# A change to a kernel

A Trainium2 kernel in raw Bass. Each change is traced through the code before it is run; then its result is given, and at the end why.

## The inputs

From the reference program:

~~~python
D_MODEL = 1024
BATCH = 1
SEQ = 256
DEPTH = 1
HEAD_DIM = 64
Q_BLOCK = 128
N_BRANCH = 4
BRANCH_WIDTH = 256
MOBA_HEADS = 4
MOBA_BLOCK = 256
MOBA_TOPK = 3
DIFF_HEADS = 4
DIFF_QK_DIM = 32
DIFF_V_DIM = 2 * DIFF_QK_DIM
SB_HEADS = 4
SWA_Q_HEADS = 4
SWA_KV_HEADS = 2
SWA_WINDOW = 128
REL_BUCKETS = 32
REL_MAX_DIST = 128
N_BIAS_HEADS = MOBA_HEADS + DIFF_HEADS + SWA_Q_HEADS
N_GROUPS = 4
EXPERTS_PER_GROUP = 8
N_EXPERTS = N_GROUPS * EXPERTS_PER_GROUP
EXPERT_TOPK = 2
D_EXPERT = 512
MOE_BLOCK = 128
NORM_EPS = 1e-6
MOBA_COLS = 3 * MOBA_HEADS * HEAD_DIM
DIFF_COLS = DIFF_HEADS * (4 * DIFF_QK_DIM + DIFF_V_DIM)
SB_COLS = 3 * SB_HEADS * HEAD_DIM
SWA_COLS = (SWA_Q_HEADS + 2 * SWA_KV_HEADS) * HEAD_DIM
IN_COLS = MOBA_COLS + DIFF_COLS + SB_COLS + SWA_COLS
kernel_name = "hybrid_gated_moba_diff_stickbreak_swa_hmoe"
_drawn_inputs = setup_inputs
def setup_inputs(seed: int = 0) -> dict:
    key = jax.random.key(seed)
    ks = jax.random.split(key, 24)
    def nrm(k, shape, scale):
        return jax.random.normal(k, shape, jnp.float32) * scale
    return {
        "x": nrm(ks[0], (BATCH, SEQ, D_MODEL), 1.0),
        "rel_bias": nrm(ks[1], (REL_BUCKETS, N_BIAS_HEADS), 0.5),
        "g_mix": 1.0 + nrm(ks[2], (DEPTH, D_MODEL), 0.02),
        "w_in": nrm(ks[3], (DEPTH, D_MODEL, IN_COLS), D_MODEL ** -0.5),
        "diff_lq1": nrm(ks[4], (DEPTH, DIFF_QK_DIM), 0.1),
        "diff_lk1": nrm(ks[5], (DEPTH, DIFF_QK_DIM), 0.1),
        "diff_lq2": nrm(ks[6], (DEPTH, DIFF_QK_DIM), 0.1),
        "diff_lk2": nrm(ks[7], (DEPTH, DIFF_QK_DIM), 0.1),
        "diff_subln": 1.0 + nrm(ks[8], (DEPTH, DIFF_V_DIM), 0.02),
        "swa_sinks": nrm(ks[9], (DEPTH, SWA_Q_HEADS), 1.0),
        "w_gate": nrm(ks[10], (DEPTH, N_BRANCH, D_MODEL, D_MODEL), D_MODEL ** -0.5),
        "w_br": nrm(ks[11], (DEPTH, N_BRANCH, BRANCH_WIDTH, D_MODEL), BRANCH_WIDTH ** -0.5),
        "w_o": nrm(ks[12], (DEPTH, D_MODEL, D_MODEL), D_MODEL ** -0.5),
        "g_ffn": 1.0 + nrm(ks[13], (DEPTH, D_MODEL), 0.02),
        "w_route_group": nrm(ks[14], (DEPTH, D_MODEL, N_GROUPS), D_MODEL ** -0.5),
        "b_route_group": nrm(ks[15], (DEPTH, N_GROUPS), 0.01),
        "w_route_expert": nrm(ks[16], (DEPTH, D_MODEL, N_EXPERTS), D_MODEL ** -0.5),
        "b_route_expert": nrm(ks[17], (DEPTH, N_EXPERTS), 0.01),
        "w1": nrm(ks[18], (DEPTH, N_EXPERTS, D_MODEL, D_EXPERT), D_MODEL ** -0.5),
        "w3": nrm(ks[19], (DEPTH, N_EXPERTS, D_MODEL, D_EXPERT), D_MODEL ** -0.5),
        "w2": nrm(ks[20], (DEPTH, N_EXPERTS, D_EXPERT, D_MODEL), D_EXPERT ** -0.5),
        "g_final": 1.0 + nrm(ks[21], (D_MODEL,), 0.02),
    }
def setup_inputs(seed=0):
    import zlib
    import numpy as np
    out = dict(_drawn_inputs(seed))
    spreads = {}
    factors = {'diff_subln': 9.782,
     'swa_sinks': 45.652,
     'b_route_group': 64.0,
     'b_route_expert': 4.767,
     'g_final': 7.523,
     'g_ffn': 3.242}
    for name, (base, spread) in spreads.items():
        noise = np.random.default_rng([zlib.crc32(name.encode()), seed]).standard_normal(out[name].shape)
        drawn = base * np.exp(spread * noise) if base else spread * noise
        out[name] = jnp.asarray(drawn.astype(out[name].dtype))
    for name, factor in factors.items():
        out[name] = (out[name] * factor).astype(out[name].dtype)
    return out
~~~

## The kernel

This version passes the check below. Parts that the changes do not touch are left out, as marked.

~~~python
from contextlib import ExitStack
import concourse.bass as bass
from concourse import mybir
F32 = mybir.dt.float32
F32R = mybir.dt.float32r
BF16 = mybir.dt.bfloat16
I32 = mybir.dt.int32
ALU = mybir.AluOpType
ACT = mybir.ActivationFunctionType
AX = mybir.AxisListType.X
P = 128
TOK = 256
NT = TOK // P
D = 1024
KD = D // P
HD = 64
EPS = 1e-6
BANK = 512
NEG = 1.0e30
C_ID, C_SLOT, C_IOTA = 0, 128, 192
C_GE, C_ONE, C_DIAG, C_W = 232, 360, 488, 872
CAP = 64
NG, EPG = 4, 8
NE = NG * EPG
DE = 512
CE = DE // P
PAIRS = NE // 2
BLOCKS = TOK // CAP
UNIT = 4096
RING, RING1 = 10, 5
EXPERT_SLOTS = (0, 8, 9, 1, 2, 3, 5, 4, 6, 7)
PAIR_UNITS = 6
PEEL = 2
STEP = 5
LOOPS = 2
LAST_PIECES = ((1, 0, 0, 0, 4), (1, 0, 0, 4, 8), (1, 2, 0, 0, 4), (1, 2, 0, 4, 8), (1, 4, 2, 0, 2), (1, 4, 2, 2, 4),
# ... lines 37 to 39 left out
PIECED = 2
LAST_COLS = (slice(0, BANK), slice(BANK, BANK + TOK), slice(BANK + TOK, D))
MAP = 3 * P
TILE_COLS = [(0, P), (P, MAP)]
A_, B_, C_BR, D_ = range(4)
QK = dict(Aq=0, Ak=2, Bq1=4, Bq2=5, Bk1=6, Bk2=7, Cq=8, Ck=10, Dq=12, Dk=14)
V_AT = [0, 256, 512, 768]
LAM_INIT = 0.2
LAST_ORDER = (0, 2, 1, 3)
# ... lines 49 to 61 left out
def hybrid_decoder_layer(nc, a, out):
# ... lines 63 to 72 left out
    with ExitStack() as ctx:
        at = [16512]
        def place(name, shape, dt=F32, offset=None):
            size = 2 if dt == BF16 else 4
            for n in shape[1:]:
                size *= n
            if offset is None:
                offset = at[0]
                at[0] += (size + 31) // 32 * 32
            return nc.alloc_sbuf_tensor_at(name, list(shape), dt, offset=offset)
        sem = lambda name: ctx.enter_context(nc.semaphore(name))
        bank = [ctx.enter_context(nc.psum_tensor(f"bank{i}", [P, BANK], F32)) for i in range(8)]
# ... lines 85 to 149 left out
        bmask = place("bmask", [12, MAP], offset=shared + 7168 + 64 + 1536)
        dvec = place("dvec", [12, MAP], offset=shared + 7168 + 64 + 3072)
        at[0] = ring_at + 4 * UNIT
        qk = place("qk", [P, 15, TOK])
        bias = place("bias", [P, 12, TOK])
        prob0 = place("prob0", [P, 2, MAP])
        prob = (prob0, prob1)
        assert at[0] <= ring_at + 3 * 4 * UNIT
# ... lines 158 to 187 left out
        dram_vec = nc.dram_tensor("dram_vec", (12, MAP), F32, kind="Internal").ap()
# ... lines 189 to 191 left out
        slot_no = cst[:, C_SLOT:C_SLOT + CAP]
        names = """cst small wr late scratch biasT hk tr1 dvec lamx lame proj projA projD scores sread norm probs
            maps logs ptps dd pt gate tanh pv oev bsq brms ob oTps oTs br mrg first_half bf x1 x2 squared
            half0 half1 scaled rs h2T hkh hkl total mTps mTh mTl hTh hTl high low wo h2ps lg_ps eg sums e2 asg
# ... lines 196 to 200 left out
        def split_count(xi, k):
            return 4 + 2 * (xi - 1) + k // 4 + 1 if xi else k // 2 + 1
        def parts(xi, piece):
            u = where[split[xi]]
            size = 4 if xi else 2
            ks = slice(size * piece, size * piece + size)
            cols = slice(BANK - TOK, BANK) if split[xi] == ("in", 5, 0) else slice(0, BANK)
            w = units[u % RING1][:].rearrange("p (k n) -> p k n", k=KD)
            return w[:, ks, cols], high[xi % 2][:, ks, cols], low[u % RING1][:, ks, cols]
        def part_free(eng, xi):
            if xi >= 2:
                kind, i, n = split[xi - 2]
                if kind == "in":
                    eng.wait_ge(s["proj"], ends[i])
                else:
                    eng.wait_ge(s["gate"], 4 * i + 2 * n + 2)
        def high_part(act, xi, piece):
            if xi == 0 and piece < 2:
                act.wait_ge(s["first_half"], 16)
            else:
                arrived(act, where[split[xi]])
            if split[xi] == ("in", 4, 0):
                act.wait_ge(s["queries"], 16 * 4)
            part_free(act, xi)
            w, hi, lo = parts(xi, piece)
            nc.scalar.activation(hi, w, ACT.Copy).then_inc(s["high"], 1)
        def low_part(eng, ops, xi, piece):
            eng.wait_ge(s["high"], split_count(xi, (4 if xi else 2) * piece))
            w, hi, lo = parts(xi, piece)
            ops.tensor_tensor(lo, w, hi.bitcast(F32), ALU.subtract).then_inc(s["low"], 1)
        def branch_parts(b):
            u = where[("br", b, 0)]
            k = u % RING1
            return u, units[k][:, 0:2 * D].rearrange("p (c n) -> p c n", c=2), br_high[k][:], br_low[k][:]
        def moe_sems(tag):
            ns = "P Pw gat xT A B sg hid hTp STp hT ST gs Y yh y0 y1 comb".split()
            return {n: sem(f"s_{tag}_{n}") for n in ns}
# ... lines 238 to 240 left out
        def arrived(eng, unit):
            eng.wait_ge(s_unit[unit % RING1], 16 * (unit // RING1 + 1))
        def slot_of(n):
            return EXPERT_SLOTS[n % RING]
        def unit_value(n, i=0):
            k = slot_of(n)
            first = EXPERT_SLOTS.index(k)
            return i * (16 * PAIR_UNITS * STEP // RING) + 16 * (slot_uses[k] + (n - first) // RING + 1)
        def free_of(n, i=0):
            p, r = divmod(n, PAIR_UNITS)
            p = i * STEP + p
            return ((main["A"], p + 1), (main["B"], p + 1), (main["Y"], 2 * p + 2))[r // 2]
        def expert_source(r, expert):
            w = (a["w1"], a["w3"], a["w2"])[r // 2]
            e = expert + r % 2
            rows = CE if r >= 4 else KD
            return w[0, bass.ds(e, 1)].rearrange("e (p k) n -> p (e k) n", p=P, k=rows)
        def unit_view(k, r):
            return units[k][:].rearrange("p (k n) -> p k n", k=(CE if r >= 4 else KD))
        def banked(first, cols):
            n = cols.start // BANK
            return bank[first + n][:, cols.start - n * BANK:cols.stop - n * BANK]
        def last_bank(piece):
            return banked(6, LAST_COLS[piece]) if piece < 2 else bank[5][:, 0:TOK]
        def turned_part(b, c):
            return bank[c][:, 0:TOK] if b == D_ else bank[7][:, c * TOK:(c + 1) * TOK]
        def halves_turned(b, c):
            return b + 1 + (c if b == D_ else 0)
        def branch_bank(b, j):
            return bank[(6, 7, 2, 3)[j] if b == D_ else 6 + j % 2]
        block = ctx.enter_context(nc.Block())
        @block.sync
        def _(sp):
# ... lines 274 to 277 left out
            def router_loads():
                sp.dma_start(gffn[:], a["g_ffn"][0].rearrange("(p k) -> p k", k=KD)).then_inc(s["wr"], 16)
                sp.dma_start(wr[:, :, 0:NG], a["w_route_group"][0].rearrange("(p k) n -> p k n", k=KD)).then_inc(s["wr"], 16)
                sp.dma_start(wr[:, :, NG:], a["w_route_expert"][0].rearrange("(p k) n -> p k n", k=KD)).then_inc(s["wr"], 16)
                sp.dma_start(rbias[:, 0:NG], a["b_route_group"][0].partition_broadcast(P)).then_inc(s["wr"], 16)
                sp.dma_start(rbias[:, NG:], a["b_route_expert"][0].partition_broadcast(P)).then_inc(s["wr"], 16)
            def small_loads():
                sp.dma_start(relb[:], a["rel_bias"]).then_inc(s["small"], 16)
                sp.dma_start(onehot[:], a["bucket_onehot"]).then_inc(s["small"], 16)
                sp.dma_start(bmask[:], a["bias_mask"]).then_inc(s["small"], 16)
                for i, n in enumerate(("diff_lq1", "diff_lk1", "diff_lq2", "diff_lk2")):
                    sp.dma_start(lqk[:, i // 2, i % 2, :], a[n][0].partition_broadcast(P)).then_inc(s["small"], 16)
                sp.dma_start(sub[:], a["diff_subln"][0].partition_broadcast(P)).then_inc(s["small"], 16)
                sp.dma_start(sinks[:], a["swa_sinks"][0].partition_broadcast(P)).then_inc(s["small"], 16)
                sp.dma_start(cst[:, C_GE:], a["constants"][:, C_GE:]).then_inc(s["tri"], 16)
            def released(u):
                kind, i, n = stream[u]
                if kind == "in":
                    sp.wait_ge(s["proj"], ends[i])
                elif kind == "gate":
                    sp.wait_ge(s["gate"], 4 * i + 2 * n + 2)
                elif kind == "br":
                    sp.wait_ge(s["br"], 4 * i + 4)
                else:
                    sp.wait_ge(s["wo"], 2 + 2 * i)
            w_in = a["w_in"][0].rearrange("(p k) n -> p k n", k=KD)
            w_o = a["w_o"][0].rearrange("(p k) n -> p k n", k=KD)
            for u, (kind, i, n) in enumerate(stream):
# ... lines 306 to 308 left out
                if kind == "in":
# ... lines 310 to 312 left out
                    if i == 4:
                        for place_of, head in enumerate((0, 2, 1, 3)):
                            to = dst[:, :, TOK + place_of * HD:TOK + (place_of + 1) * HD]
                            head_cols = src[:, :, TOK + head * HD:TOK + (head + 1) * HD]
                            sp.dma_start(to, head_cols).then_inc(s["queries"], 16)
                        src, dst = src[:, :, 0:TOK], dst[:, :, 0:TOK]
# ... lines 319 to 335 left out
            def load_expert_unit(n, i=0, loop=False):
# ... lines 337 to 346 left out
                else:
                    sp.wait_ge(*free_of(n - RING, i))
                p, r = divmod(n, PAIR_UNITS)
                sp.dma_start(unit_view(slot_of(n), r), expert_source(r, (i * STEP + p) * 2)).then_inc(s_unit[slot_of(n)], 16)
            head = 2 * PAIR_UNITS
            for n in range(RING):
                load_expert_unit(n)
            for half in range(2):
                for n in (RING, RING + 1):
                    if half == 0:
                        sp.wait_ge(s["half_up"], 1)
                    else:
                        sp.wait_ge(*free_of(n - RING))
                    part = (slice(None), slice(2 * half, 2 * half + 2), slice(None))
                    r = n % PAIR_UNITS
                    dst, src = unit_view(slot_of(n), r)[part], expert_source(r, 2)[part]
                    sp.dma_start(dst, src).then_inc(s_unit[slot_of(n)] if half else s["early"], 16)
            assert head == RING + 2
            span = STEP * PAIR_UNITS
            with sp.Fori(0, LOOPS) as i:
                for n in range(head, head + span):
                    load_expert_unit(n, i, loop=True)
            count = PAIRS * PAIR_UNITS
            for n in range(head + LOOPS * span, count - PIECED * PAIR_UNITS):
                load_expert_unit(n)
            sp.wait_ge(s["pos"], 1)
            sp.dma_start(gfin[:], a["g_final"].partition_broadcast(P)).then_inc(s["late"], 16)
            for i, (before_last, r, n_half, k0, k1) in enumerate(LAST_PIECES):
                cols = slice(None) if n_half == 2 else slice(n_half * BANK, (n_half + 1) * BANK)
                n0 = count - (before_last + 1) * PAIR_UNITS + r
                for n in (n0, n0 + 1):
# ... lines 378 to 390 left out
            for t in range(NT):
                for n in range(2):
                    sp.wait_ge(*((s[("half0", "half1")[t]], 1) if n == 0 else (s["scaled"], t + 1)))
                    cols = slice(n * BANK, (n + 1) * BANK)
                    sp.dma_start(out[0, t * P:(t + 1) * P, cols], xg[:, t, cols]).then_inc(s["stored"], 16)
            sp.wait_ge(s["stored"], 16 * 2 * NT)
        @block.gpsimd
        def _(pool):
            pool.wait_ge(s["dvec"], 1)
            pool.dma_start(dram_vec, dvec[:]).then_inc(s["scratch"], 16)
            pool.wait_ge(s["scratch"], 16)
            pool.dma_start(bias[:], bass.AP(dram_vec.tensor, 0, [[1, P], [MAP, 12], [1, TOK]])).then_inc(s["biasT"], 16)
            for t in range(NT):
                for n in range(2):
# ... lines 405 to 412 left out
        def _(act):
            chain = [0]
            def link(ins):
                chain[0] += 1
                ins.then_inc(s["chain_a"], 1)
                act.wait_ge(s["chain_a"], chain[0])
            def root(n, src, scale, dst, done):
                act.wait_ge(s["sums"], n)
                nc.scalar.activation(dst, src, ACT.Sqrt, bias=eps, scale=scale).then_inc(done, 1)
# ... lines 422 to 428 left out
            def block_out(i):
                unit, col, kind, to, scale = blocks[i]
                src = bank[i % 8][:, 0:TOK]
                if kind in "TK":
                    return qk[:, to, :], src, scale
                if kind == "V":
                    return vv[:, to[1], V_AT[to[0]]:V_AT[to[0]] + 256], src, scale
                return vv[:, :, V_AT[3]:V_AT[3] + P], src.rearrange("p (t n) -> p t n", t=NT), scale
# ... lines 437 to 457 left out
            def exponentials(st):
                b, h = divmod(st, 4)
                par = st % 2
                pr = prob[par]
# ... lines 462 to 466 left out
                else:
                    act.wait_ge(s["sread"], st + 1)
                if b == C_BR:
                    link(nc.scalar.activation(pr[:, 1, :], pr[:, 0, :], ACT.Abs))
                    link(nc.scalar.activation(pr[:, 1, :], pr[:, 1, :], ACT.Exp, scale=-1.0))
                    return
                for mp in range(2 if b == B_ else 1):
                    for t, (c0, c1) in enumerate(TILE_COLS):
                        last = nc.scalar.activation(pr[:, mp, c0:c1], pr[:, mp, c0:c1], ACT.Exp, scale=-1.0,
                                                    bias=nm[:, par, mp, t:t + 1], accum_out=lsum[:, par, mp, t:t + 1])
                last.then_inc(s["maps"] if b == B_ else s["probs"], 1)
            def keys_on_rows(st):
                if st >= 1:
                    act.wait_ge(s["pv"], st)
                if st // 4 == C_BR:
                    act.wait_ge(s["dd"], st % 4 + 1)
                    nc.scalar.activation(pT[:], prob[st % 2][:, 0, :], ACT.Exp).then_inc(s["pt"], 1)
                else:
                    act.wait_ge(s["ptps"], st + 1)
                    nc.scalar.activation(pT[:], bank[2][:, 0:MAP], ACT.Copy).then_inc(s["pt"], 1)
            def turned_high(b, c=1):
                act.wait_ge(s["oTps"], halves_turned(b, c))
                if b >= 1:
                    act.wait_ge(s["br"], 4 * b)
                if b == D_:
                    nc.scalar.activation(oT_hi[:, c, :], turned_part(b, c), ACT.Copy).then_inc(s["oTh"], 1)
                else:
                    nc.scalar.activation(oT_hi[:].rearrange("p c t -> p (c t)"), bank[7][:], ACT.Copy).then_inc(s["oTh"], 1)
            exponentials(0)
            for st in range(16):
                b, h = divmod(st, 4)
                ahead = st + 1 if st < 15 else None
                keys_on_rows(st)
                if b == C_BR and h == 0:
                    turned_high(1)
                if ahead:
                    exponentials(ahead)
                if b in (B_, D_) and h == 0:
                    turned_high(b - 1)
                if ahead and ahead // 4 == C_BR:
                    l = prob[ahead % 2][:, 1, :]
                    nc.scalar.activation(l, l, ACT.Ln, bias=unit1).then_inc(s["logs"], 1)
# ... lines 509 to 516 left out
                if st == 15:
                    turned_high(D_, 0)
                n, t = divmod(h, 2)
                act.wait_ge(s["gate"], st + 1)
                if b >= 1:
# ... lines 522 to 532 left out
            for j in range(4):
                t, i = divmod(j, 2)
                act.wait_ge(s["mTps"], j + 1)
                nc.scalar.activation(hT_hi[:, 4 * i:4 * i + 4, t * P:(t + 1) * P],
                                     bank[j][:].rearrange("p (k t) -> p k t", k=4), ACT.Copy, scale=0.5).then_inc(s["mTh"], 1)
            link(nc.scalar.activation(warm, unit1, ACT.Sqrt))
            def second_part(t):
                act.wait_ge(s["hkl"], 2 * t + 1)
                nc.scalar.activation(hk_2[:, t, :, :], rest[:, t, :, :], ACT.Copy).then_inc(s["hkh"], 1)
# ... lines 542 to 573 left out
            def first_half_squared(done):
                for t in range(NT):
                    nc.scalar.activation(rest[:, t, 0:4, :], bank[2 * t][:].rearrange("p (k q) -> p k q", q=P), ACT.Square,
                                         accum_out=ss4[:, t, 0:1]).then_inc(done, 1)
# ... lines 578 to 614 left out
        def _(dve):
            chain = [0]
            def link(ins):
                chain[0] += 1
                ins.then_inc(s["chain_d"], 1)
                dve.wait_ge(s["chain_d"], chain[0])
            def squares(t, junk):
                nc.vector.tensor_tensor_reduce(out=junk, in0=x[:, t, :], in1=x[:, t, :], scale=1.0, scalar=0.0,
                                               op0=ALU.mult, op1=ALU.add, accum_out=ss[:, t:t + 1]).then_inc(s["sums"], 1)
            def normalise(t, n, done):
                dve.wait_ge(s["rms"], n)
                link(nc.vector.reciprocal(rs[:, t:t + 1], rs[:, t:t + 1]))
                nc.vector.tensor_scalar(hk[:, t, :, :], x[:, t, :].rearrange("p (q k) -> p k q", k=KD),
                                        rs[:, t:t + 1], None, ALU.mult).then_inc(done, 1)
# ... lines 629 to 645 left out
            dve.wait_ge(s["table"], 1)
            nc.vector.tensor_tensor(dvec[:], bank[7][0:12, 0:MAP], bmask[:], ALU.add).then_inc(s["dvec"], 1)
            dve.wait_ge(s["tri"], 16)
            nc.vector.tensor_scalar(before_bf[:], at_or_after, -1.0, 1.0, ALU.mult, ALU.add).then_inc(s["bf"], 1)
# ... lines 650 to 658 left out
            def block_out(i):
                unit, col, kind, to, scale = blocks[i]
                src = bank[i % 8][:, 0:TOK]
                if kind in "TK":
                    return qk[:, to, :], src, scale
                if kind == "V":
                    return vv[:, to[1], V_AT[to[0]]:V_AT[to[0]] + 256], src, scale
                return vv[:, :, V_AT[3]:V_AT[3] + P], src.rearrange("p (t n) -> p t n", t=NT), scale
# ... lines 667 to 675 left out
            def biased(par, mp, src, table):
                for t, (c0, c1) in enumerate(TILE_COLS):
                    keys = bias[:, table, 127::-1] if t == 0 else bias[:, table, 255::-1]
                    last = nc.vector.tensor_tensor_reduce(out=prob[par][:, mp, c0:c1], in0=src[:, c0:c1], in1=keys,
                                                          scale=1.0, scalar=4.0 * NEG, op0=ALU.add, op1=ALU.min,
                                                          accum_out=nm[:, par, mp, t:t + 1])
                return last
            def front(st):
                b, h = divmod(st, 4)
                par = st % 2
                dve.wait_ge(s["scores"], st + 1)
                if st >= 2:
                    dve.wait_ge(s["pt"], st - 1)
                if b == B_:
                    biased(par, 0, bank[0], 4 + h)
                    biased(par, 1, bank[1], 4 + h).then_inc(s["sread"], 1)
                elif b == C_BR:
                    nc.vector.tensor_tensor(prob[par][:, 0, :], bank[par][:, 0:MAP], cst[:, C_DIAG:C_DIAG + MAP],
                                            ALU.add).then_inc(s["sread"], 1)
                else:
                    biased(par, 0, bank[par], h if b == A_ else 8 + h).then_inc(s["sread"], 1)
                    if b == D_:
                        dve.wait_ge(s["sread"], st + 1)
                        nc.vector.tensor_scalar(nm[:, par, 0, :], nm[:, par, 0, :], nsink[:, h:h + 1], None,
                                                ALU.min).then_inc(s["norm"], 1)
            def difference(st):
# ... lines 702 to 705 left out
                link(nc.vector.tensor_scalar(lsum[:, par, 1, :], lsum[:, par, 1, :], neg_lam, None, ALU.mult))
                for t, (c0, c1) in enumerate(TILE_COLS):
                    link(nc.vector.tensor_scalar(pr[:, 1, c0:c1], pr[:, 1, c0:c1], lsum[:, par, 1, t:t + 1],
                                                 None, ALU.mult))
                for t, (c0, c1) in enumerate(TILE_COLS):
                    last = nc.vector.scalar_tensor_tensor(out=pr[:, 0, c0:c1], in0=pr[:, 0, c0:c1],
                                                          scalar=lsum[:, par, 0, t:t + 1], in1=pr[:, 1, c0:c1],
                                                          op0=ALU.mult, op1=ALU.add)
                last.then_inc(s["probs"], 1)
            def softplus(st):
                pr = prob[st % 2]
                dve.wait_ge(s["logs"], st % 4 + 1)
                nc.vector.scalar_tensor_tensor(out=pr[:, 1, :], in0=pr[:, 0, :], scalar=0.0, in1=pr[:, 1, :],
                                               op0=ALU.max, op1=ALU.add).then_inc(s["probs"], 1)
            def log_weights(st):
                pr = prob[st % 2]
                dve.wait_ge(s["ptps"], st + 1)
                nc.vector.tensor_tensor(pr[:, 0, :], pr[:, 0, :], bank[2][:, 0:MAP], ALU.subtract).then_inc(s["dd"], 1)
            def head_output(st):
                b, h = divmod(st, 4)
                par = st % 2
                if b in (A_, D_):
                    dve.wait_ge(s["probs"], st + 1)
                    if b == D_:
# ... lines 730 to 742 left out
            def head_squares_summed():
                dve.wait_ge(s["oev"], 8)
                sq = head_squares[:].rearrange("p c (g d) -> p (c g) d", d=HD)
                link(nc.vector.tensor_tensor(sq, heads, heads, ALU.mult))
                nc.vector.tensor_reduce(rms, sq, AX, ALU.add).then_inc(s["bsq"], 1)
            def head_norms_end():
                dve.wait_ge(s["brms"], 1)
                link(nc.vector.reciprocal(rms, rms))
                link(nc.vector.tensor_tensor(heads, heads, rms.unsqueeze(2).broadcast_to([P, 8, HD]), ALU.mult))
                nc.vector.tensor_tensor(heads, heads, sub[:].unsqueeze(1).broadcast_to([P, 8, HD]),
                                        ALU.mult).then_inc(s["ob"], 1)
            def turned(b, c=1):
                dve.wait_ge(s["oTh"], halves_turned(b, c))
                if b == D_:
                    nc.vector.tensor_tensor(oT_lo[:, c, :], turned_part(b, c), oT_hi[:, c, :].bitcast(F32),
                                            ALU.subtract).then_inc(s["oTs"], 1)
                else:
                    nc.vector.tensor_tensor(oT_lo[:].rearrange("p c t -> p (c t)"), bank[7][:],
                                            oT_hi[:].bitcast(F32).rearrange("p c t -> p (c t)"),
                                            ALU.subtract).then_inc(s["oTs"], 1)
            def merge(b, j):
                n, t = divmod(LAST_ORDER[j] if b == D_ else j, 2)
                cols = slice(n * BANK, (n + 1) * BANK)
                chunk = sig[:, t, cols]
                dve.wait_ge(s["br"], 4 * b + j + 1)
# ... lines 768 to 777 left out
            for st in range(16):
                b, h = divmod(st, 4)
                ahead = st + 1 if st < 15 else None
                if ahead:
                    front(ahead)
                if b == C_BR:
                    log_weights(st)
                if b >= 1 and h == 0:
# ... lines 786 to 795 left out
                if b >= 1 and st < 15:
                    merge(b - 1, h)
                if ahead and ahead // 4 == C_BR and ahead != 8:
                    softplus(ahead)
                if st == 7:
# ... lines 801 to 810 left out
            def merged_low(t):
                for i in range(2):
                    dve.wait_ge(s["mTh"], 2 * t + i + 1)
                    ks, rows = slice(4 * i, 4 * i + 4), slice(t * P, (t + 1) * P)
                    nc.vector.scalar_tensor_tensor(out=hT_lo[:, ks, rows], in0=bank[2 * t + i][:].rearrange("p (k t) -> p k t", k=4),
                                                   scalar=0.5, in1=hT_hi[:, ks, rows].bitcast(F32),
                                                   op0=ALU.mult, op1=ALU.subtract).then_inc(s["mTl"], 1)
            turned(D_, 1)
# ... lines 819 to 826 left out
            def add_product(t, n):
                dve.wait_ge(s["wo"], 2 * n + t + 1)
                cols = slice(n * BANK, (n + 1) * BANK)
                return nc.vector.tensor_tensor(x[:, t, cols], x[:, t, cols], bank[4 + 2 * t + n][:], ALU.add)
            for t in range(NT):
                link(add_product(t, 0))
            for t in range(NT):
                add_product(t, 1).then_inc(s["x1"], 1)
                for i in range(2):
# ... lines 836 to 838 left out
                    dve.wait_ge(s["h2ps"], 2 * t + i + 1)
                    ks = slice(4 * i, 4 * i + 4)
                    nc.vector.tensor_tensor(h2T[:, ks, t * P:(t + 1) * P], bank[2 * t + i][:].rearrange("p (k t) -> p k t", k=4),
                                            gffn[:, ks].unsqueeze(2).broadcast_to([P, 4, P]), ALU.mult).then_inc(s["h2T"], 1)
            V = nc.vector
# ... lines 844 to 846 left out
            R = NG + NE
# ... lines 848 to 885 left out
            def picks(z, p, pair, first=False):
                if not first:
                    dve.wait_ge(z["gat"], 2 * p)
                    dve.wait_ge(z["STp"], p)
                V.tensor_tensor(pick[:].rearrange("p t (g s) -> p t g s", g=2),
                                slot[:, :, bass.ds(2 * pair, 2)].unsqueeze(3).broadcast_to([P, NT, 2, CAP]),
                                slot_no.unsqueeze(1).unsqueeze(1).broadcast_to([P, NT, 2, CAP]),
                                ALU.is_equal).then_inc(z["P"], 1)
            def gates_of_pair(z, p, pair, first=False):
                if not first:
                    dve.wait_ge(z["STp"], p)
                V.tensor_copy(pair_gate[:], gate3[:, :, bass.ds(2 * pair, 2), :]).then_inc(z["Pw"], 1)
            def turned_picks(z, p, first=False, to=pickT):
                dve.wait_ge(z["STp"], p + 1)
                if not first:
                    dve.wait_ge(z["hid"], p)
                    if to is pickT:
                        dve.wait_ge(z["comb"], p)
                V.tensor_copy(to[:].rearrange("p t q -> p (t q)"), bank[6][:, 0:TOK]).then_inc(z["ST"], 1)
                V.tensor_tensor_reduce(out=gate_sum[:].rearrange("p t g c -> p (t g c)"), in0=bank[6][:, TOK:TOK + 12],
                                       in1=own_gate[:].rearrange("p t g c -> p (t g c)"), scale=1.0, scalar=0.0,
                                       op0=ALU.mult, op1=ALU.add, accum_out=slot_gate[:]).then_inc(z["gs"], 1)
            def gathered(z, p, first=False):
                for half in range(2):
                    dve.wait_ge(z["gat"], 2 * p + half + 1)
                    if not first:
                        dve.wait_ge(z["B"], p)
                    V.tensor_tensor(xT[:, 4 * half:4 * half + 4, :],
                                    bank[6 + half][:].rearrange("p (k q) -> p k q", k=4),
                                    gffn[:, 4 * half:4 * half + 4].unsqueeze(2).broadcast_to([P, 4, P]),
                                    ALU.mult).then_inc(z["xT"], 1)
            def hidden(z, p, first=False):
                dve.wait_ge(z["sg"], p + 1)
                dve.wait_ge(z["B"], p + 1)
                dve.wait_ge(z["gs"], p + 1)
                if not first:
                    dve.wait_ge(z["hTp"], p)
                V.scalar_tensor_tensor(out=hid[:], in0=sg[:], scalar=slot_gate[:], in1=bank[5][:],
                                       op0=ALU.mult, op1=ALU.mult).then_inc(z["hid"], 1)
            def outputs(z, p, first=False):
                if not first:
                    dve.wait_ge(z["comb"], p)
                for n in range(2):
                    dve.wait_ge(z["yh"], 2 * p + n + 1)
                    cols = slice(n * BANK, (n + 1) * BANK)
                    V.tensor_tensor(y_lo[:, cols], bank[6 + n][:], y_hi[:, cols].bitcast(F32),
                                    ALU.subtract).then_inc((z["y0"], z["y1"])[n], 1)
            def experts(p, first=False, last=False):
                gates_of_pair(main, p, p, first)
                turned_picks(main, p, first, last_pickT if last else pickT)
                if not last:
                    picks(main, p + 1, p + 1)
                hidden(main, p, first)
                if not last:
                    gathered(main, p + 1)
                    outputs(main, p, first)
# ... lines 942 to 969 left out
            def first_half_weighted(squared, done):
                for t in range(NT):
                    dve.wait_ge(squared, t + 1)
                    V.tensor_tensor(xg[:, t, 0:BANK], bank[2 * t][:], gfin[:, 0:BANK], ALU.mult).then_inc(done, 1)
# ... lines 974 to 1009 left out
        def _(pe):
            mm = nc.tensor.matmul
            pe.wait_ge(s["cst"], 32)
            for t in range(NT):
                pe.wait_ge(s["hk"], t + 1)
                for k in range(KD):
                    c = (k % 2) * TOK + t * P
                    last = nc.tensor.transpose(bank[4 + k // 2][:, c:c + P], hk[:, t, k, :], ident)
                    if t == NT - 1 and k % 2:
                        last.then_inc(s["tr1"], 1)
            def three(dst, a_hi, a_lo, b_hi, b_lo, first, last):
                mm(dst, a_hi, b_hi, start=first, stop=False)
                mm(dst, a_hi, b_lo, start=False, stop=False)
                return mm(dst, a_lo, b_hi, start=False, stop=last)
            def project(i, t, ks):
                u, col, kind, to, scale = blocks[i]
                hi, lo = high[u % 2], low[u % RING1]
                dst = bank[i % 8]
                for k in ks:
                    pe.wait_ge(s["hTl"], k // 2 + 1)
                    pe.wait_ge(s["low"], split_count(u, k))
                    go = (k == 0, k == KD - 1)
                    if kind == "T":
                        c = slice(col, col + P)
                        last = three(dst[:, 0:TOK], hi[:, k, c], lo[:, k, c], hT_hi[:, k, :], hT_lo[:, k, :], *go)
                    else:
                        rows = slice(t * P, (t + 1) * P)
                        to_cols = rows if kind == "W" else slice(0, TOK)
                        c = slice(col, col + (P if kind == "W" else TOK))
                        last = three(dst[:, to_cols], hT_hi[:, k, rows], hT_lo[:, k, rows], hi[:, k, c], lo[:, k, c], *go)
                return last
            for quarter in range(4):
                for i in range(ends[0]):
                    last = project(i, None, range(2 * quarter, 2 * quarter + 2))
                    if quarter == 3:
                        last.then_inc(s["proj"], 1)
            pe.wait_ge(s["small"], 16 * 9)
            mm(bank[7][0:12, 0:MAP], relb[:], onehot[:], start=True, stop=True).then_inc(s["table"], 1)
            for i in range(ends[0], len(blocks)):
                kind, to = blocks[i][2:4]
                if i == 7:
                    pe.wait_ge(s["dvec"], 1)
                if i >= 8:
                    pe.wait_ge((s["projA"], s["projD"])[i % 2], (i - 8) // 2 + 1)
                for t in range(NT) if kind == "W" else [to[1] if kind == "V" else None]:
                    last = project(i, t, range(KD))
                last.then_inc(s["proj"], 1)
            nb = len(blocks)
            for b in (0, 4):
                i = max(i for i in range(nb) if i % 8 == b)
                pe.wait_ge((s["projA"], s["projD"])[i % 2], i // 2 + 1)
            def qk_rows(b, h):
                half = slice((h % 2) * HD, (h % 2) * HD + HD)
                if b == A_:
                    return [(QK["Aq"] + h // 2, QK["Ak"] + h // 2, half)]
                if b == B_:
                    rows = slice(32 * h, 32 * h + 32)
                    return [(QK["Bq1"], QK["Bk1"], rows), (QK["Bq2"], QK["Bk2"], rows)]
                if b == C_BR:
                    return [(QK["Cq"] + h // 2, QK["Ck"] + h // 2, half)]
                return [(QK["Dq"] + h % 2, QK["Dk"], slice((h // 2) * HD, (h // 2) * HD + HD))]
            def scores(st):
                b, h = divmod(st, 4)
                if st >= 1:
                    pe.wait_ge(s["sread"], st)
                maps = qk_rows(b, h)
                for i, (qb, kb, r) in enumerate(maps):
                    dst = bank[i if b == B_ else st % 2]
                    if b == C_BR:
                        mm(dst[:, 0:TOK], qk[r, kb, 0:P], qk[r, qb, :], start=True, stop=True)
                        last = mm(dst[:, TOK:MAP], qk[r, kb, P:TOK], qk[r, qb, P:TOK], start=True, stop=True)
                    else:
                        mm(dst[:, 0:P], qk[r, qb, 0:P], qk[r, kb, 0:P], start=True, stop=True)
                        last = mm(dst[:, P:MAP], qk[r, qb, P:TOK], qk[r, kb, :], start=True, stop=True)
                last.then_inc(s["scores"], 1)
            def gate_half(st, half):
                b, h = divmod(st, 4)
                n, t = divmod(h, 2)
                xi = split.index(("gate", b, n))
                hi, lo = high[xi % 2], low[where[split[xi]] % RING1]
                pe.wait_ge(s["low"], split_count(xi, 4 * half))
                if half == 0 and st >= 2:
                    pe.wait_ge(s["tanh"], st - 1)
                rows = slice(t * P, (t + 1) * P)
                for k in range(4 * half, 4 * half + 4):
                    last = three(bank[4 + st % 2][:], hT_hi[:, k, rows], hT_lo[:, k, rows], hi[:, k, :], lo[:, k, :],
                                 k == 0, k == KD - 1)
                if half:
                    last.then_inc(s["gate"], 1)
            def middle(st):
                pe.wait_ge(s["probs"], st + 1)
                if st >= 1:
                    pe.wait_ge(s["pt"], st)
                if st // 4 == C_BR:
                    mm(bank[2][:, 0:MAP], at_or_after, prob[st % 2][:, 1, :], start=True, stop=False, skip_group_check=True)
                    last = mm(bank[2][:, P:TOK], ones, prob[st % 2][:, 1, TOK:MAP], start=False, stop=True,
                              skip_group_check=True)
                else:
                    for c in range(3):
                        last = nc.tensor.transpose(bank[2][:, c * P:(c + 1) * P], prob[st % 2][:, 0, c * P:(c + 1) * P],
                                                   ident)
                last.then_inc(s["ptps"], 1)
            def values(st):
                b, h = divmod(st, 4)
                pe.wait_ge(s["pt"], st + 1)
                if st >= 1:
                    pe.wait_ge(s["oev"], st)
                c = V_AT[b] + (h if b != D_ else h // 2) * HD
                mm(bank[3][:, 0:HD], pT[:, 0:P], vv[:, 0, c:c + HD], start=True, stop=True)
                mm(bank[3][:, HD:2 * HD], pT[:, P:TOK], vv[:, 0, c:c + HD], start=True, stop=False)
                mm(bank[3][:, HD:2 * HD], pT[:, TOK:MAP], vv[:, 1, c:c + HD], start=False, stop=True).then_inc(s["pv"], 1)
            def turn(b, halves=range(2)):
                if b == B_:
                    pe.wait_ge(s["ob"], 1)
                pe.wait_ge(s["oev"], 4 * b + 2 * halves[-1] + 2)
                if b == D_:
                    pe.wait_ge(s["sread"], 16)
                elif b >= 1:
                    pe.wait_ge(s["mrg"], 4 * b)
                for c in halves:
                    for t in range(NT):
                        last = nc.tensor.transpose(turned_part(b, c)[:, t * P:(t + 1) * P], o[:, t, c * P:(c + 1) * P], ident)
                last.then_inc(s["oTps"], 1)
            def branch(b, j, halves=range(2)):
                n, t = divmod(LAST_ORDER[j] if b == D_ else j, 2)
                u, w, hi, lo = branch_parts(b)
                pe.wait_ge(s["brl"], b + 1)
                pe.wait_ge(s["oTs"], halves_turned(b, halves[-1]))
                if b == D_ and j >= 2:
                    pe.wait_ge((s["pt"], s["oev"])[j % 2], 16)
                elif 4 * b + j >= 2:
                    pe.wait_ge(s["mrg"], 4 * b + j - 1)
                rows, cols = slice(t * P, (t + 1) * P), slice(n * BANK, (n + 1) * BANK)
                for c in halves:
                    last = three(branch_bank(b, j)[:], oT_hi[:, c, rows], oT_lo[:, c, rows], hi[:, c, cols], lo[:, c, cols],
                                 c == 0, c == 1)
                if c == 1:
                    last.then_inc(s["br"], 1)
            scores(0)
            for st in range(16):
                b, h = divmod(st, 4)
                gate_half(st, 0)
                if st < 15:
                    scores(st + 1)
                else:
                    turn(D_, [0])
                if st == 0:
                    pe.wait_ge(s["projA"], (nb + 1) // 2)
                    pe.wait_ge(s["projD"], nb // 2)
                middle(st)
                if b in (B_, D_) and h == 0:
                    turn(b - 1)
                gate_half(st, 1)
                if b == C_BR and h == 0:
                    turn(1)
                values(st)
                if b >= 1 and st < 15:
                    branch(b - 1, h)
                if st == 14:
                    branch(b - 1, 3)
            branch(D_, 0, [0])
            turn(D_, [1])
            branch(D_, 1, [0])
            def turn_tile(t, rows, done):
                for i in range(2):
                    for kk in range(4):
                        k_th = rows[:, t, :].rearrange("p (q k) -> p k q", k=KD)[:, 4 * i + kk, :]
                        last = nc.tensor.transpose(bank[2 * t + i][:, kk * P:(kk + 1) * P], k_th, ident)
                    last.then_inc(done, 1)
            def out_product(t, n, ks=range(KD)):
                xi = split.index(("wo", n, 0))
                hi, lo = high[xi % 2], low[where[split[xi]] % RING1]
                rows = slice(t * P, (t + 1) * P)
                for k in ks:
                    pe.wait_ge(s["mTl"], 2 * t + k // 4 + 1)
                    pe.wait_ge(s["low"], split_count(xi, k))
                    last = three(bank[4 + 2 * t + n][:], hT_hi[:, k, rows], hT_lo[:, k, rows], hi[:, k, :], lo[:, k, :],
                                 k == 0, k == KD - 1)
                if ks[-1] == KD - 1:
                    last.then_inc(s["wo"], 1)
            def route(t, ks=range(KD)):
                for k in ks:
                    pe.wait_ge(s["h2T"], 2 * t + k // 4 + 1)
                    last = mm(bank[4 + t][:, 0:NG + NE], h2T[:, k, t * P:(t + 1) * P], wr[:, k, :],
                              start=(k == 0), stop=(k == KD - 1))
                if ks[-1] == KD - 1:
                    last.then_inc(s["lg_ps"], 1)
            branch(D_, 0, [1])
            branch(D_, 1, [1])
# ... lines 1199 to 1230 left out
            def gather_half(z, p, half):
                for k in range(4 * half, 4 * half + 4):
                    c = (k % 4) * P
                    for t in range(NT):
                        for i, part in enumerate((hk_1, hk_2, hk_3)):
                            last = mm(bank[6 + half][:, c:c + P], part[:, t, k, :], pick[:, t, :],
                                      start=(t == 0 and i == 0), stop=(t == NT - 1 and i == 2))
                last.then_inc(z["gat"], 1)
            def gather(z, p, half, first=False):
                if half == 0:
                    pe.wait_ge(z["P"], p + 1)
                    if not first:
                        pe.wait_ge(z["gs"], p)
                gather_half(z, p, half)
# ... lines 1245 to 1258 left out
            def turn_hidden(z, p):
                pe.wait_ge(z["hid"], p + 1)
                for c in range(CE):
                    c_th = hid[:].rearrange("p (q c) -> p c q", c=CE)[:, c, :]
                    last = nc.tensor.transpose(bank[4][:, c * P:(c + 1) * P], c_th, ident)
                last.then_inc(z["hTp"], 1)
            def turn_picks(z, p):
                pe.wait_ge(z["Pw"], p + 1)
                for t in range(NT):
                    mm(bank[6][:, t * P:(t + 1) * P], pick[:, t, :], ident_bf[:], start=True, stop=True)
                    last = mm(bank[6][:, TOK + 6 * t:TOK + 6 * t + 6], pick[:, t, :],
                              pair_gate[:, t, :, :].rearrange("p g c -> p (g c)"), start=True, stop=True)
                last.then_inc(z["STp"], 1)
            def down_last(z, p, slots, here, piece, cs):
                cols = LAST_COLS[piece]
                for c in cs:
                    here(4, (piece > 0) * CE + c)
                    for g in range(2):
                        rhs = units[slots[4 + g]][:].rearrange("p (c n) -> p c n", c=CE)
                        last = mm(last_bank(piece)[g * CAP:(g + 1) * CAP, :], hidT[:, c, g * CAP:(g + 1) * CAP],
                                  rhs[:, c, cols], start=(c == 0), stop=(c == CE - 1))
                if c == CE - 1:
                    last.then_inc(z["Y"], 1)
            def combine_last(z, p, piece):
                cols = LAST_COLS[piece]
                pe.wait_ge((z["y0"], z["y1"], z["y1"])[piece], p + max(piece, 1))
                for t in range(NT):
                    mm(banked(2 * t, cols), last_pickT[:, t, :], y_hi[:, cols], start=False, stop=False, skip_group_check=True)
                    mm(banked(2 * t, cols), last_pickT[:, t, :], y_lo[:, cols], start=False, stop=True,
                       skip_group_check=True).then_inc(s["total"], 1)
            def down(z, p, slots, here, fresh=True, by_rows=False):
                pe.wait_ge(z["hT"], p + 1)
                steps = [n * CE + c for c in range(CE) for n in range(2)] if by_rows else range(2 * CE)
                for step in steps:
                    n, c = divmod(step, CE)
                    if c == 0 and fresh:
                        pe.wait_ge(z["xT"], 2 * p + 3 + n)
# ... lines 1296 to 1302 left out
            def combine(z, p, halves=range(2)):
                pe.wait_ge(z["ST"], p + 1)
                for n in halves:
                    pe.wait_ge((z["y0"], z["y1"])[n], p + 1)
                    cols = slice(n * BANK, (n + 1) * BANK)
                    for t in range(NT):
                        mm(bank[2 * t + n][:], pickT[:, t, :], y_hi[:, cols], start=False, stop=False, skip_group_check=True)
                        last = mm(bank[2 * t + n][:], pickT[:, t, :], y_lo[:, cols], start=False, stop=False,
                                  skip_group_check=True)
                if n == 1:
                    last.then_inc(z["comb"], 1)
# ... lines 1314 to 1316 left out
                def here(r, step):
                    if before_last is not None:
                        for piece, (pair, matrix, n_half, k0, k1) in enumerate(LAST_PIECES):
                            if pair == before_last and r == matrix and step == CE * (n_half % 2) + k0:
                                pe.wait_ge(s_last[piece], 32)
                    elif step == 0:
                        for q in (r, r + 1):
                            pe.wait_ge(s_unit[slots[q]], unit_value(n0 + q, i))
                        if n0 + r == RING:
                            pe.wait_ge(s["early"], 32)
# ... lines 1327 to 1376 left out
                        def here(r, step):
                            for w in (r, r + 1) if step == 0 else ():
                                pe.wait_ge(s_over_unit[w], 16 * q + 16)
# ... lines 1380 to 1389 left out
_INS = ["x", "rel_bias", "g_mix", "w_in", "diff_lq1", "diff_lk1", "diff_lq2", "diff_lk2", "diff_subln", "swa_sinks",
        "w_gate", "w_br", "w_o", "g_ffn", "w_route_group", "b_route_group", "w_route_expert", "b_route_expert",
        "w1", "w3", "w2", "g_final"]
def _constants():
# ... lines 1394 to 1404 left out
    c[:, C_DIAG + 2 * P:C_DIAG + 3 * P] = diag
    dist = np.arange(MAP) - (P - 1)
    n = np.maximum(dist, 0)
    large = 16 + (np.log(np.maximum(n, 1) / 16) / math.log(128 / 16) * 16).astype(np.int32)
    bucket = np.where(n < 16, n, np.minimum(large, 31))
    onehot = np.zeros((32, MAP), np.float32)
    seen = (dist >= 0) & (dist < TOK)
    onehot[bucket[seen], np.nonzero(seen)[0]] = -1.0
    mask = np.zeros((12, MAP), np.float32)
    mask[:, dist < 0] = NEG
    mask[8:, dist >= 128] = NEG
    return {"constants": c, "bucket_onehot": onehot, "bias_mask": mask}
def kernel(**inputs):
# ... lines 1418 to 1422 left out
    for name, value in list(inputs.items()) + list(_constants().items()):
        v = np.ascontiguousarray(value)
        arrays[f"in_{name}"] = v
        args[name] = nc.dram_tensor(f"in_{name}", v.shape, mybir.dt.from_np(v.dtype), kind="ExternalInput").ap()
    out = nc.dram_tensor("out", (1, TOK, D), F32, kind="ExternalOutput").ap()
# ... lines 1428 to 1430 left out
~~~

## The check

Each version is built for the chip and then run in the instruction-level simulator with its race detector on. The run must end, and the outputs must be finite and agree with the reference within bounds. A version can fail by a data race, a semaphore race, a deadlock, NaN or inf, wrong values, a read of memory that it has not written, or a refusal by the build. The simulator fills memory that was never written with NaN and refuses most reads of bytes that still belong to an earlier tile.

## Change 1, to the kernel above

~~~diff
--- before.py
+++ after.py
@@ -1055,7 +1055,7 @@
                     last = project(i, t, range(KD))
                 last.then_inc(s["proj"], 1)
             nb = len(blocks)
-            for b in (0, 4):
+            for b in (0, 1, 4):
                 i = max(i for i in range(nb) if i % 8 == b)
                 pe.wait_ge((s["projA"], s["projD"])[i % 2], i // 2 + 1)
             def qk_rows(b, h):
@@ -1082,6 +1082,28 @@
                         mm(dst[:, 0:P], qk[r, qb, 0:P], qk[r, kb, 0:P], start=True, stop=True)
                         last = mm(dst[:, P:MAP], qk[r, qb, P:TOK], qk[r, kb, :], start=True, stop=True)
                 last.then_inc(s["scores"], 1)
+            def scores_of_two(st):
+                b, h = divmod(st, 4)
+                if st >= 1:
+                    pe.wait_ge(s["sread"], st)
+                for t in range(NT):
+                    for head in range(2):
+                        qb, kb, r = qk_rows(b, h + head)[0]
+                        dst, c0, c1 = bank[head], *TILE_COLS[t]
+                        rows = slice(t * P, (t + 1) * P)
+                        if b == C_BR:
+                            c0, c1 = ((0, TOK), (TOK, MAP))[t]
+                            last = mm(dst[:, c0:c1], qk[r, kb, rows], qk[r, qb, t * P:TOK], start=True, stop=True)
+                        else:
+                            last = mm(dst[:, c0:c1], qk[r, qb, rows], qk[r, kb, 0:(t + 1) * P], start=True, stop=True)
+                        if t:
+                            last.then_inc(s["scores"], 1)
+            def scores_ahead(st):
+                if st // 4 in (A_, C_BR):
+                    if st % 2 == 0:
+                        scores_of_two(st)
+                else:
+                    scores(st)
             def gate_half(st, half):
                 b, h = divmod(st, 4)
                 n, t = divmod(h, 2)
@@ -1145,12 +1167,12 @@
                                  c == 0, c == 1)
                 if c == 1:
                     last.then_inc(s["br"], 1)
-            scores(0)
+            scores_ahead(0)
             for st in range(16):
                 b, h = divmod(st, 4)
                 gate_half(st, 0)
                 if st < 15:
-                    scores(st + 1)
+                    scores_ahead(st + 1)
                 else:
                     turn(D_, [0])
                 if st == 0:
~~~

### Trace

1. The diff, hunk by hunk.
   - `for b in (0, 1, 4):` adds one PE wait on `s["projA"]` or `s["projD"]` before the attention loop.
   - New `scores_of_two(st)` writes `bank[0]` and `bank[1]` from `qk`, waits `s["sread"]` and increments `s["scores"]` twice.
   - New `scores_ahead(st)` calls it for even `st` in A_ and C_BR, nothing for odd `st` there, and `scores(st)` for B_ and D_.
   - The two call sites `scores(0)` and `scores(st + 1)` become `scores_ahead`. Only the PE stream changes.

2. Value of the added wait. `blocks` is built in `projection_blocks`, which is left out. For b = 1 every matching `i` is odd, so the wait is `projD >= i//2 + 1`. The printed reuse wait `pe.wait_ge((s["projA"], s["projD"])[i % 2], (i - 8) // 2 + 1)` uses the same numbering: odd block j is evacuated when projD reaches j//2 + 1. With 17 as an example, odd blocks 1, 3, ..., 17 are nine and the threshold is 9. The threshold is reachable.

3. Could that wait deadlock, if DVE placed `front(0)` ahead of the evacuation of that bank-1 block? `front(0)` needs `scores >= 1`, which PE now gives only after the new wait. In the version before, `scores(1)` wrote `bank[1]` with `pe.wait_ge(s["sread"], 1)` as its only applicable protection, because the full `projD` wait came later at `if st == 0:`. The reuse waits inside the projection loop reach block i-8 only, so they do not cover the last user of bank 1. That version ran clean under the race detector, so the evacuation had to come before the DVE's sread increment in `front(0)`. The lines around the DVE evacuation loop are partly left out, but that ordering is forced. The evacuation needs only `proj`, which PE raises earlier. No cycle.

4. Is the added wait needed and sufficient for the first `scores_of_two(0)`? It writes `bank[0]` (last evacuated by ACT, covered by b = 0) and `bank[1]` (now covered by b = 1). `gate_half(0, 0)` writes `bank[4]`, covered by b = 4. Bank 2 (`middle`) and bank 5 (`gate_half(1, .)`) come after the full waits at st = 0. The table matmul sits in bank 7. The initial write is covered by the new wait line.

5. Operands of `scores_of_two(0)`. `qk_rows(A_, 0)` gives (0, 2, rows 0:64) and `qk_rows(A_, 1)` gives (0, 2, rows 64:128). Both heads share the blocks that `scores(0)` already read; only the row half differs, and each block's evacuation `qk[:, to, :]` writes all 128 partitions. For st = 2, heads 2 and 3 use blocks 1 and 3. For st = 8, heads 0 and 1 use Cq 8 and Ck 10; for st = 10, 9 and 11. From st = 2 on, everything follows the full projA/projD waits of st = 0. No unwritten read.

6. Shapes. A_, t = 0: output columns 0:128, lhsT 64x128, rhs `kb, 0:128`. t = 1: columns 128:384, lhsT `P:TOK`, rhs `0:256`, width 256. This equals the two matmuls of `scores`. C_BR, t = 0: columns 0:256, lhsT `kb, 0:128`, rhs `qb, 0:256`; t = 1: columns 256:384, lhsT `kb, 128:256`, rhs `qb, 128:256`. Same again. 384 fp32 is within one bank. The star assignment `dst, c0, c1 = bank[head], *TILE_COLS[t]` is valid Python and unpacks three values.

7. Flags and row tiles. Issue order is head 0 t0, head 1 t0, head 0 t1, head 1 t1. Every matmul has `start=True, stop=True` and its own columns, so clearing has_written bits loses nothing: no group accumulates across the pair. The Trainium skill's PSUM page warns that two matmuls from different row tiles may not write the same bank at once. Here rows 0:64 go only to `bank[0]` and rows 64:128 only to `bank[1]`. Adjacent matmuls on different row tiles are therefore in different banks, while the two in one bank share a row tile. No collision arises within the pair.

8. The count on `s["scores"]`. Each head increments on its t = 1 matmul. After call 0: 2. After call 2: 4. B_ calls 4 to 7 give 5 to 8. Call 8 gives 10, call 10 gives 12, D_ gives 13 to 16. `front(st)` waits `st + 1`. `front(0)` at 1 reads `bank[0]`: head 0 t1 is the incrementing matmul, and the Trainium skill's TensorE page states that matmuls start and end in program order, so both pieces of head 0 are there. Head 1's t1 may then still be writing `bank[1]` while DVE reads `bank[0]`: different banks. `front(1)` at 2 reads `bank[1]`, complete. Parity holds because `st` is even, so head equals `st % 2`.

9. Overwrites. At trip 1, `scores_of_two(2)` waits `sread >= 2`, meaning `front(0)` and `front(1)` have read both banks. At trip 3, `scores(4)` waits 4. At trip 7, `scores_of_two(8)` waits 8; `front(7)` increments on its second `biased`, after both banks are read. At trip 9, `scores_of_two(10)` waits 10. At trip 11, `scores(12)` waits 12. Trip 15 turns D_ with `sread` 16, unchanged. Every write to bank 0 or 1 finds its last reader counted.

10. Can those waits hang? DVE runs `front(st + 1)` in trip st. At PE trip 1 the wait is for sread 2, from `front(1)` in DVE trip 0, which needs scores 2, already given. At PE trip 9 the wait is for sread 10, from `front(9)`, needing scores 10 (given at trip 7) and `pt >= 8`, raised by `keys_on_rows(7)` after `middle(7)`, which PE issues in trip 7. These are the same thresholds `scores(2)` and `scores(10)` used. Skipped odd calls remove a wait only. No cycle.

11. Odd heads now become available earlier; does `front(1)` or `front(9)` lose an implied order? Previously `scores(st)` for odd `st` followed `gate_half(st - 1, 0)` and `sread >= st`. `front(3)` and later fronts write `prob[par]` under `dve.wait_ge(s["pt"], st - 1)`, which implies that PE `middle(st - 2)` and the ACT reads of that buffer are done. `nm[:, par]` has its ACT reader before the same pt. `front(1)` writes `prob1` and `nm[:, 1]`; the placement of `prob1` is left out, so an overlay with `gate_half(0, 0)` operands cannot be excluded from print. Those operands (`hT_hi`, `hT_lo`, the split parts) stay in use for later gate halves, however, so an overlay on the first two would already have broken the passing code. Projection reads finished before `scores` rose.

12. Weighing. No fault was found. The riskiest new access is the early write of `bank[1]` by `scores_of_two(0)`; `for b in (0, 1, 4):` with its projD wait closes it, and `pe.wait_ge(s["sread"], st)` closes later ones. The remaining doubt is an unseen overlay of `prob1`. The forecast is that the version passes with the same values.

Verdict before the run: it passes the check (chance of passing: 92 in 100).

### Result

The version passed the check. It also gave the right result on a Trainium2 chip.

## Why change 1 passed

A near version failed with a data race:

~~~text
PsumBankConflict: PSUM bank conflict (core 0): PE WRITE(bank1) and the earlier DVE READ(bank1) both use PSUM bank 1, partitions 0-31, and nothing orders them: the earlier instruction is DVE instruction #49 and engine PE is only synchronized with DVE instructions through #48.
Prior Instruction I-1267 : DVE TensorScalarPtr wait:S[s_proj]>=18 out=[dt.float32@vv_108_set+1408:[[1792, 128], [1, 256]]] in=[dt.float32@bank1_set:[[512, 128], [1, 256]], 1] op0=AluOpType.mult reverse0=False op1=AluOpType.bypass reverse1=False apply_transpose=False is_tensor_scalar_addr=False is_scalar_tensor_tensor=False is_tensor_tensor_scan=False negate_second_output=False  update:S[s_projD]++1
[cut]
~~~

From that version to this one:

~~~diff
--- before.py
+++ after.py
@@ -1056,5 +1056,5 @@
                 last.then_inc(s["proj"], 1)
             nb = len(blocks)
-            for b in (0, 4):
+            for b in (0, 1, 4):
                 i = max(i for i in range(nb) if i % 8 == b)
                 pe.wait_ge((s["projA"], s["projD"])[i % 2], i // 2 + 1)
~~~

The easiest place to break is the first `scores_of_two(0)`. Its head 1 writes `bank[1]` straight after the projections, while `scores(0)` wrote only `bank[0]`. The last projection block in bank 1 is evacuated by DVE, and the waits for b in `(0, 4)` are both on `projA`, because their `i` is even, so neither waits for that read; the full `projA`/`projD` waits come later, at `if st == 0:`.

The added `1` in `for b in (0, 1, 4):` makes PE wait for `s["projD"]` to reach `i // 2 + 1` first. The near version lacks just that number. Its message names a PE write to bank1 against the earlier DVE read, the `TensorScalarPtr` that waits `S[s_proj]>=18`, reads `bank1_set` and increments `s_projD`; PE was synchronized with DVE only through #48, and the read is #49.

The rule is the PSUM page's: two engines in one bank and quadrant at once collide, and the hardware does not arbitrate.

Before the change, `scores(1)` was the first such write, behind `sread >= 1`; DVE raises that in `front(0)`, likely after the evacuation in its in-order queue (the evacuation loop is left out). Later pairs are held by `pe.wait_ge(s["sread"], st)`.

The trace in hindsight. The forecast was right. Step 4 decided it: it named the early write of `bank[1]` and the b = 1 wait that covers it, and the near version's run confirms that this wait is needed. Step 2's example fits the message: `s_proj` at 18 points to block 17, in bank 1, threshold 9. Steps 2 and 3 rest on left-out lines (`projection_blocks`, the DVE evacuation loop); step 3 inferred their order from the passing run. Step 3 claims too much when it calls the `sread` wait the only applicable protection and the order forced: `gate_half(0, 0)` also waits on `s["low"]` before `scores(1)`, and the lines that call `low_part` are left out. The pass settles step 11's doubt about `prob1` for the simulator, and the chip gave the right result in its run.

To carry over. When a change moves a matmul's first write of a PSUM bank earlier, find the last engine that read that bank and check that a wait that covers that read, such as one on its own count, precedes the new write.
